# A change to a kernel

A Trainium2 kernel in Tile. Each change is traced through the code before it is run; then its result is given, and at the end why.

## The inputs

From the reference program:

~~~python
D_MODEL = 1024
BATCH = 1
SEQ = 512
DEPTH = 1
D_MIX = D_MODEL
D_ATTN = D_MIX // 2
D_LRU = D_MIX - D_ATTN
HEAD_DIM = 64
V_DIM = 2 * HEAD_DIM
N_ATTN_HEADS = D_ATTN // V_DIM
N_LRU_BLOCKS = 8
LRU_BLOCK = D_LRU // N_LRU_BLOCKS
CONV_WIDTH = 4
CONV_PAD = (CONV_WIDTH // 2, CONV_WIDTH - 1 - CONV_WIDTH // 2)
LRU_C = 8.0
MIX_IN = 3 * D_ATTN + 2 * D_LRU
D_FF = ((8 * D_MODEL // 3 + 127) // 128) * 128
ROPE_THETA = 10000.0
Q_BLOCK = 128
EPS = 1e-6
N_SUB = 3
_first_inputs = first_inputs
_narrow_inputs = first_inputs
DEPTH_2 = 2
GRID_W = 64
CTX_LEN = 256
N_Q_HEADS = 8
N_KV_HEADS = 2
Q_PER_KV = N_Q_HEADS // N_KV_HEADS
ATTN_WIDTH = N_Q_HEADS * HEAD_DIM
KV_WIDTH = N_KV_HEADS * HEAD_DIM
POOL_WINDOWS = (2, 4, 8, 16)
POOL_GROUP = 128
POOL_WIDTH = POOL_GROUP * len(POOL_WINDOWS)
SG_GROUPS = 4
SG_GROUP_WIDTH = 128
SG_CHUNK = 128
SG_WIDTH = SG_GROUPS * SG_GROUP_WIDTH
CONV_WIDTH_2 = 512
CONV_K = 3
EVEN_IN = ATTN_WIDTH + 2 * KV_WIDTH + POOL_WIDTH
TOP_K = 2
def setup_inputs(seed=0):
    out = dict(first_inputs(seed))
    for name, value in second_inputs(seed + 1).items():
        if name != "x":
            out[name + "_2"] = value
    return out
def setup_inputs(seed=0):
    import zlib
    import numpy as np
    out = dict(_drawn_inputs(seed))
    spreads = {}
    factors = {'ctx_2': 5.707,
     'q_gain_2': 8.0,
     'k_gain_2': 8.0,
     'sg_gain_2': 4.797,
     'router_g_b_2': 23.122,
     'router_e_b_2': 24.818,
     'sg_b_2': 3.463}
    for name, (base, spread) in spreads.items():
        noise = np.random.default_rng([zlib.crc32(name.encode()), seed]).standard_normal(out[name].shape)
        drawn = base * np.exp(spread * noise) if base else spread * noise
        out[name] = __import__('jax').numpy.asarray(drawn.astype(out[name].dtype))
    for name, factor in factors.items():
        out[name] = (out[name] * factor).astype(out[name].dtype)
    return out
~~~

## The kernel

This version passes the check below. Parts that the changes do not touch are left out, as marked.

~~~python
from contextlib import ExitStack
import numpy as np
import concourse.bass as bass
import concourse.tile as tile
from concourse import mybir
F32 = mybir.dt.float32
F32R = mybir.dt.float32r
BF16 = mybir.dt.bfloat16
FP16 = mybir.dt.float16
I32 = mybir.dt.int32
AF = mybir.ActivationFunctionType
OP = mybir.AluOpType
AX = mybir.AxisListType
PSUM = bass.MemoryType.PSUM
ET = mybir.EngineType
P = 128
D = 1024
S = 512
KD = D // P
EPS = 1e-6
DFF = 2816
NF = DFF // P
FF_PARTS = (6, 6, 5, 5)
NE = 16
NX = 3
NBLK = 23
BIGIDX = 1024.0
LAMBDA_INIT = 0.8 - 0.6 * float(np.exp(-0.3 * 0))
VEC = {}
_o = 0
for _n, _w in (
    ("b_ada", 72), ("norm_g", 48), ("mod_b", 96), ("n1g", 16), ("n2g", 16), ("conv_w", 16), ("conv_b", 4),
    ("lru_b", 16), ("lru_lam", 8), ("subln", 1), ("q_gain", 1), ("k_gain", 1), ("pool_scale", 4),
    ("conv2_w", 12), ("rbias", 2), ("invf", 1),
):
    VEC[_n] = (_o, _w)
    _o += _w
NVEC = _o
MAT = {n: i for i, n in enumerate(("ident", "perm1", "perm2", "bd64", "ones1024", "ones128"))}
MC = {}
_o = 0
for _n, _w in (("iota", 128), ("prio", 4), ("one16", 16), ("tok", 4)):
    MC[_n] = _o
    _o += _w
NMC = _o
def halves():
    return (slice(0, 256), slice(256, 512))
class Prog:
    def __init__(self, tc, A, ctx, nk4=27, nhf=10, nraw=3, nw=10, nmv=3):
        self.tc, self.nc, self.A = tc, tc.nc, A
        self.n = 0
        self.cp = ctx.enter_context(tc.tile_pool(name="cp", bufs=1))
        self.k4p = ctx.enter_context(tc.tile_pool(name="k4", bufs=nk4))
        self.rawp = ctx.enter_context(tc.tile_pool(name="raw", bufs=nraw))
        self.wp = ctx.enter_context(tc.tile_pool(name="w", bufs=nw))
        self.mvp = ctx.enter_context(tc.tile_pool(name="mv", bufs=nmv))
        self.hfp = ctx.enter_context(tc.tile_pool(name="hf", bufs=nhf))
        self.smp = ctx.enter_context(tc.tile_pool(name="sm", bufs=2))
        self.psp = ctx.enter_context(tc.tile_pool(name="ps", bufs=1, space=PSUM))
        self.dr = ctx.enter_context(tc.tile_pool(name="dr", bufs=1, space=bass.MemoryType.DRAM))
        self.bgq = []
    def nm(self, s):
        self.n += 1
        return f"{s}_{self.n}"
    def k4(self, dt=F32, s="k4"):
        return self.k4p.tile([P, 1024], dt, name=self.nm(s), tag="k4")
    def raw(self):
        return self.rawp.tile([P, 1024], F32, name=self.nm("raw"), tag="raw")
    def w(self):
        return self.wp.tile([P, 1024], F32R, name=self.nm("w"), tag="w")
    def aux(self, dt=F32, s="aux"):
        return self.mvp.tile([P, 1024], dt, name=self.nm(s), tag="mv")
    def hf(self, dt=F32, s="hf"):
        return self.hfp.tile([P, 256], dt, name=self.nm(s), tag="hf")
    def pg(self, dt=F32, s="pg"):
        return self.hfp.tile([P, 512], dt, name=self.nm(s), tag="pg", bufs=5)
    def sm(self, w, dt=F32, tag=None, bufs=2, p=P):
        return self.smp.tile([p, w], dt, name=self.nm("sm"), tag=tag or f"s{w}", bufs=bufs)
    def cst(self, w, dt=F32, s="c"):
        n = self.nm(s)
        return self.cp.tile([P, w], dt, name=n, tag=n)
    def psa(self, dt=F32):
        return self.psp.tile([P, 512], dt, name=self.nm("pa"), tag="pa", bufs=4)
    def psb(self, dt=F32):
        return self.psp.tile([P, 1024], dt, name=self.nm("pb"), tag="pb", bufs=2)
    def vec(self, name, i=0, n=1):
        o = VEC[name][0] + i
        return self.vecs[:, o:o + n]
    def mat(self, name):
        i = MAT[name]
        return self.mats[:, i * P:(i + 1) * P]
    def hilo(self, src, hi, lo):
        self.nc.scalar.copy(hi, src)
        self.nc.vector.tensor_sub(lo, src, hi.bitcast(F32))
    def mm3(self, p, wh, wl, xh, xl, start, stop):
        mm = self.nc.tensor.matmul
        mm(p, wh, xh, start=start, stop=False)
        mm(p, wh, xl, start=False, stop=False)
        mm(p, wl, xh, start=False, stop=stop)
    def wload(self, src, a, w):
        raw, hi, lo = self.raw(), self.w(), self.w()
        n = a * w
        dst = raw[:, :n]
        if a > 1:
            dst = dst.rearrange("p (a w) -> p a w", a=a)
        self.nc.sync.dma_start(dst, src)
        self.hilo(raw[:, :n], hi[:, :n], lo[:, :n])
        return hi, lo
    def wchunk(self, arr, i):
        return self.wload(arr[i], 1, arr.shape[-1])
    def setup(self):
        nc, A = self.nc, self.A
        self.x = []
        xt = [self.k4(F32, "x") for _ in range(4)]
        srep = self.k4(F32, "srep")
        nc.sync.dma_start(srep, A["c_rep"][0])
        self.s1 = srep
        nc.scalar.activation(srep, srep, AF.Silu)
        self.vecs = self.cst(NVEC)
        nc.sync.dma_start(self.vecs, A["vecs"])
        self.mats = self.cst(len(MAT) * P)
        nc.sync.dma_start(self.mats, A["mats"])
        for i in range(4):
            nc.sync.dma_start(xt[i], A["xT"][i])
        self.set_x(xt)
        self.xs = self.dr.tile([4, P, 1024], F32, name="xs", tag="xs")
        self.eps = self.cst(1)
        nc.vector.memset(self.eps, EPS)
    def set_x(self, tiles):
        self.xt = tiles
        self.x = [t[:, j * 512:(j + 1) * 512] for t in tiles for j in range(2)]
    def spill_x(self):
        for i, t in enumerate(self.xt):
            self.nc.sync.dma_start(self.xs[i], t)
        self.xt = self.x = None
    def load_x(self):
        tiles = [self.k4(F32, "x") for _ in range(4)]
        for i, t in enumerate(tiles):
            self.nc.sync.dma_start(t, self.xs[i])
        self.set_x(tiles)
    def mv_group(self, arr, g, outs, now=False):
        def step(m):
            def go():
                if now:
                    w = self.k4(F32, "mv")
                else:
                    w = self.aux()
                self.nc.sync.dma_start(w, arr[g * 8 + m])
                for i, (s, dst) in enumerate(outs):
                    last = i == len(outs) - 1
                    junk = w if last else self.k4(F32, "junk")
                    self.nc.vector.scalar_tensor_tensor(
                        junk, w, 1.0, s, op0=OP.mult, op1=OP.mult, accum_out=dst[:, m:m + 1])
            return go
        for m in range(8):
            if now:
                step(m)()
            else:
                self.bgq.append(step(m))
    def bg(self, n):
        for _ in range(min(n, len(self.bgq))):
            self.bgq.pop(0)()
    def bg_flush(self):
        self.bg(len(self.bgq))
    def queue(self, fn):
        self.bgq.append(fn)
    def gvec(self, s="gv"):
        return self.cst(8, F32, s)
    def rstd_into(self, out, t, m, ps, n):
        nc = self.nc
        nc.scalar.activation(out, ps, AF.Abs_reciprocal_sqrt, bias=self.eps[:, 0:1], scale=1.0)
        nc.vector.tensor_scalar(m, ps, EPS, -0.5, op0=OP.add, op1=OP.mult)
        nc.vector.tensor_mul(t, out, out)
        nc.vector.tensor_mul(t, t, m)
        nc.vector.scalar_tensor_tensor(out, t, 1.5, out, op0=OP.add, op1=OP.mult)
    def rstd_half(self, acc):
        p = self.psa()
        self.nc.tensor.matmul(p[:, :256], self.mat("ones1024"), acc, start=True, stop=True)
        r, t, m = self.hf(), self.hf(), self.hf()
        self.rstd_into(r, t, m, p[:, :256], 256)
        return r
    def sq_add(self, src, acc, first):
        nc = self.nc
        if first:
            nc.scalar.square(acc, src)
        else:
            s = self.hf()
            nc.scalar.square(s, src)
            nc.gpsimd.tensor_add(acc, acc, s)
    def prenorm(self, hs, acc, G, sh, h, x=None):
        nc = self.nc
        x = x or self.x
        r = self.rstd_half(acc)
        for k in range(KD):
            t = self.hf()
            nc.vector.tensor_mul(t, x[k][:, hs], r)
            if isinstance(h[k], tuple):
                hi, lo = h[k]
                nc.scalar.activation(hi[:, hs], t, AF.Identity, bias=sh[:, k:k + 1], scale=G[:, k:k + 1])
                nc.vector.tensor_scalar(t, t, G[:, k:k + 1], sh[:, k:k + 1], op0=OP.mult, op1=OP.add)
                nc.vector.tensor_sub(lo[:, hs], t, hi[:, hs].bitcast(F32))
            else:
                nc.vector.tensor_scalar(h[k][:, hs], t, G[:, k:k + 1], sh[:, k:k + 1], op0=OP.mult, op1=OP.add)
    def postnorm(self, hs, acc, y, Gp):
        nc = self.nc
        r = self.rstd_half(acc)
        acc2 = self.hf(F32, "acc")
        for m in range(KD):
            t = self.hf()
            nc.vector.tensor_mul(t, y[m][:, hs], r)
            xm = self.x[m][:, hs]
            nc.vector.scalar_tensor_tensor(xm, t, Gp[:, m:m + 1], xm, op0=OP.mult, op1=OP.add)
            self.sq_add(xm, acc2, m == 0)
        return acc2
    def alloc_split(self, n=KD):
        out = []
        for i in range(0, n, 2):
            a, b = self.k4(F32R, "hh"), self.k4(F32R, "hl")
            for j in range(2):
                if i + j < n:
                    out.append((a[:, j * 512:(j + 1) * 512], b[:, j * 512:(j + 1) * 512]))
        return out
    def alloc_f32(self, n=KD):
        out = []
        for i in range(0, n, 2):
            a = self.k4(F32, "pg")
            out += [a[:, 0:512], a[:, 512:1024]][:n - i]
        return out
    def ffn(self, h, win, wout, boundary, split=2, bg=0):
        nc = self.nc
        y = None
        f0 = 0
        for part, nf in enumerate(FF_PARTS):
            act = []
            fs = list(range(f0, f0 + nf))
            f0 += nf
            def gate_up(pair, at, cols, n):
                (gh, gl), (uh, ul) = pair
                pg, pu = self.psa(), self.psa()
                for p, wh, wl in ((pg, gh, gl), (pu, uh, ul)):
                    for k in range(KD):
                        ks = slice(k * P, (k + 1) * P)
                        self.mm3(p[:, :n], wh[:, ks], wl[:, ks], h[k][0][:, cols], h[k][1][:, cols], k == 0, k == KD - 1)
                ah, al = at[:, 0:512][:, cols], at[:, 512:1024][:, cols]
                sv = self.pg()[:, :n]
                nc.scalar.activation(sv, pg[:, :n], AF.Silu)
                nc.vector.tensor_mul(sv, sv, pu[:, :n])
                self.hilo(sv, ah, al)
            first = fs[:split] if part == 0 else []
            pairs = [(self.wchunk(win, 2 * f), self.wchunk(win, 2 * f + 1)) for f in first]
            act = [self.k4(F32R, "act") for f in first]
            for hs in halves() if first else ():
                for pr, at in zip(pairs, act):
                    gate_up(pr, at, hs, 256)
            self.bg(bg * len(first))
            for f in fs[len(first):]:
                at = self.k4(F32R, "act")
                act.append(at)
                gate_up((self.wchunk(win, 2 * f), self.wchunk(win, 2 * f + 1)), at, slice(0, 512), 512)
                self.bg(bg)
            last = part == len(FF_PARTS) - 1
            if y is None:
                y = self.alloc_f32()
            for hs in halves() if last else (slice(0, 512),):
                n = 256 if last else 512
                acc = self.hf(F32, "acc") if last else None
# ... lines 267 to 281 left out
    def proj(self, p, w, h, cols=slice(0, 512)):
        wh, wl = w
        for k in range(KD):
            ks = slice(k * P, (k + 1) * P)
            self.mm3(p, wh[:, ks], wl[:, ks], h[k][0][:, cols], h[k][1][:, cols], k == 0, k == KD - 1)
    def proj_tok(self, arr, i0, h):
        ps = [self.psb(), self.psb()]
        for i in range(4):
            wh, wl = self.wchunk(arr, i0 + i)
            for b in range(4):
                bs = slice(b * P, (b + 1) * P)
                p = ps[b // 2][:, (b % 2) * 512:(b % 2) * 512 + 512]
                for j in range(2):
                    k = 2 * i + j
                    ws = slice(j * 512, j * 512 + 512)
                    self.mm3(p, h[k][0][:, bs], h[k][1][:, bs], wh[:, ws], wl[:, ws], k == 0, k == KD - 1)
        return [ps[b // 2][:, (b % 2) * 512:(b % 2) * 512 + 512] for b in range(4)]
# ... lines 299 to 338 left out
    def rope(self, src, perm, cos, sin, hi, lo):
        nc = self.nc
        n = src.shape[-1]
        pp = self.psa()[:, :n]
        nc.tensor.matmul(pp, self.mat(perm), src, start=True, stop=True)
        t, u = self.pg()[:, :n], self.pg()[:, :n]
        nc.gpsimd.tensor_mul(t, src, cos)
        nc.vector.tensor_mul(u, pp, sin)
        nc.vector.tensor_add(t, t, u)
        self.hilo(t, hi, lo)
# ... lines 349 to 384 left out
    def lru_in(self, c, arr, h, w=None):
        A = self.k4(F32, "xc")
        p = self.psa()
        self.proj(p, w or self.wchunk(arr, c), h)
        self.nc.scalar.copy(A[:, 512:], p)
        return A
    def lru_chunk(self, c, A, wg, h, arr, iy, rec):
# ... lines 392 to 397 left out
        B = self.k4(F32R, "xcs")
        xh, xl = B[:, :512], B[:, 512:]
        self.hilo(xc, xh, xl)
        T = []
# ... lines 402 to 429 left out
        py = self.psa()
# ... lines 431 to 436 left out
        nc.vector.scalar_tensor_tensor(g, g, 1.0, py, op0=OP.add, op1=OP.mult)
        nc.vector.scalar_tensor_tensor(rec, tr[:, :512], 0.25, g, op0=OP.mult, op1=OP.mult)
    def diff_qk(self, hd, arr, h, cs):
        out = []
        for j in range(2):
            p = self.psa()
            self.proj(p, self.wchunk(arr, 12 + 2 * hd + j), h)
            s = self.pg()
            self.nc.scalar.copy(s, p)
            t = self.k4(F32R, "qk")
            self.rope(s, "perm1", cs[:, :512], cs[:, 512:], t[:, :512], t[:, 512:])
            out.append(t)
        return out
# ... lines 450 to 490 left out
    def mixer1(self, h, cs, evac, done):
        nc, A = self.nc, self.A
        arr = A["mix_in"]
        X = [self.k4(F32, "xc") for _ in range(2)]
# ... lines 495 to 524 left out
    def head_norm(self, ps, gain, n):
        nc = self.nc
        sq = self.pg()[:, :n]
        nc.scalar.square(sq, ps)
        pm = self.psa()[:, :n]
        nc.tensor.matmul(pm, self.mat("bd64"), sq, start=True, stop=True)
        r, t = self.pg()[:, :n], self.pg()[:, :n]
        self.rstd_into(r, t, sq, pm, n)
        nc.vector.scalar_tensor_tensor(t, ps, gain, r, op0=OP.mult, op1=OP.mult)
        return t
# ... lines 535 to 545 left out
        def put_v(p, n, blk):
            s = self.pg()[:, :n]
            nc.scalar.copy(s, p)
            pt = self.psa()[:, :n]
            for b in range(n // P):
                nc.tensor.transpose(pt[:, b * P:(b + 1) * P], s[:, b * P:(b + 1) * P], self.mat("ident"))
            o = slice(blk * P, blk * P + n)
            self.hilo(pt, vh[:, o], vl[:, o])
# ... lines 554 to 571 left out
        def project_q(c):
            p = self.psa()
            self.proj(p, self.wchunk(arr, 2 + c), h)
            q = self.k4(F32R, "q")
            self.rope(self.head_norm(p, self.vec("q_gain"), 512), "perm2", cos, sin, q[:, :512], q[:, 512:])
            return q
# ... lines 578 to 624 left out
    def pool_chunk(self, g, arr, h, pw, edge, out):
# ... lines 626 to 629 left out
        X = self.k4(F32, "px")
        T = [self.k4(F32, "py") for _ in range(min(g + 1, 2))]
# ... lines 632 to 648 left out
        py = self.psa()
# ... lines 650 to 719 left out
    def moe_consts(self):
# ... lines 721 to 732 left out
        self.ytab = self.dr.tile([NBLK * P, D], F32, name="ytab", tag="ytab")
        z = self.k4(F32, "z")
        nc.vector.memset(z, 0.0)
        for b in range(NE + NX, NBLK):
            nc.sync.dma_start(self.ytab[b * P:(b + 1) * P, :], z)
    def mcv(self, name, n):
        o = MC[name]
        return self.mc[:, o:o + n]
    def router_half(self, l, hs, h, L):
        nc = self.nc
        p = self.psa()
        for k in range(KD):
            nc.tensor.matmul(p[:20, :256], self.rw[l][:, k * 20:(k + 1) * 20], h[k][:, hs], start=k == 0, stop=k == KD - 1)
        nc.vector.tensor_scalar(L[:, hs], p[:20, :256], self.vec("rbias", l)[:20], None, op0=OP.add)
    def table_half(self, i, h, tab):
        nc = self.nc
        for b in (2 * i, 2 * i + 1):
            bs = slice(b * P, (b + 1) * P)
            pt = self.psb()
            for k in range(KD):
                nc.tensor.transpose(pt[:, k * P:(k + 1) * P], h[k][:, bs], self.mat("ident"))
            t = self.k4(F32, "ht")
            nc.scalar.copy(t[:, :512], pt[:, :512])
            nc.vector.tensor_copy(t[:, 512:], pt[:, 512:])
            nc.sync.dma_start(tab[bs, :], t)
    def route(self, L):
        nc = self.nc
        V = nc.vector
        tt = V.tensor_tensor
        sm = lambda w, s, dt=F32: self.sm(w, dt, tag="r_" + s, bufs=1)
        pt = self.psa()
        for b in range(4):
            nc.tensor.transpose(pt[:, b * 20:(b + 1) * 20], L[:, b * P:(b + 1) * P], self.mat("ident")[:20, :20])
        lg = sm(80, "lg")
        V.tensor_copy(lg, pt[:, :80])
        lg3 = lg.rearrange("p (b e) -> p b e", b=4)
        gl = lg3[:, :, 0:4]
        r4 = lambda t: t.rearrange("p (b e) -> p b e", b=4)
        u4 = lambda t: t.unsqueeze(2)
        bc = lambda t: t.unsqueeze(2).to_broadcast((P, 4, 4))
        prio = self.mcv("prio", 4).unsqueeze(1).to_broadcast((P, 4, 4))
        def first_max(x, m, oh, tmp):
            V.tensor_reduce(u4(m), x, axis=AX.X, op=OP.max)
            tt(r4(oh), x, bc(m), OP.is_ge)
            tt(r4(oh), r4(oh), prio, OP.mult)
            V.tensor_reduce(u4(tmp), r4(oh), axis=AX.X, op=OP.max)
            tt(r4(oh), r4(oh), bc(tmp), OP.is_equal)
        mg, ohg, tmp = sm(4, "mg"), sm(16, "ohg"), sm(4, "tmp")
        first_max(gl, mg, ohg, tmp)
        ex = sm(16, "ex")
        tt(r4(ex), gl, bc(mg), OP.subtract)
        nc.scalar.activation(ex, ex, AF.Exp)
        gp = sm(4, "gp")
        V.tensor_reduce(u4(gp), r4(ex), axis=AX.X, op=OP.add)
        es, t16 = sm(16, "es"), sm(16, "t16")
        for g in range(4):
            og = r4(ohg)[:, :, g:g + 1].to_broadcast((P, 4, 4))
            eg = lg3[:, :, 4 + 4 * g:8 + 4 * g]
            if g == 0:
                tt(r4(es), eg, og, OP.mult)
            else:
                tt(r4(t16), eg, og, OP.mult)
                tt(es, es, t16, OP.add)
        oh = [sm(16, "oh0"), sm(16, "oh1")]
        m = [sm(4, "m0"), sm(4, "m1")]
        first_max(r4(es), m[0], oh[0], tmp)
        V.scalar_tensor_tensor(es, oh[0], -1e30, es, op0=OP.mult, op1=OP.add)
        first_max(r4(es), m[1], oh[1], tmp)
        W = sm(8, "W" + str(self.layer))
        dd = sm(4, "dd")
        tt(dd, m[1], m[0], OP.subtract)
        nc.scalar.activation(dd, dd, AF.Exp)
        V.scalar_tensor_tensor(gp, dd, 1.0, gp, op0=OP.add, op1=OP.mult)
        V.reciprocal(W[:, 0:4], gp)
        tt(W[:, 4:8], W[:, 0:4], dd, OP.mult)
        E = sm(128, "E")
        E4 = E.rearrange("p (c b e) -> p c b e", c=2, b=4)
        for c in range(2):
            for g in range(4):
                tt(E4[:, c, :, 4 * g:4 * g + 4], r4(oh[c]), r4(ohg)[:, :, g:g + 1].to_broadcast((P, 4, 4)), OP.mult)
        Sb = sm(64, "Sb", BF16)
        tt(Sb, E[:, 0:64], E[:, 64:128], OP.add)
        pp = self.psa()
        for b in range(4):
            for a in range(b + 1):
                lhs = self.tri[:, 0:P] if a == b else self.tri[:, P:2 * P]
                nc.tensor.matmul(pp[:, b * 16:(b + 1) * 16], lhs, Sb[:, a * 16:(a + 1) * 16], start=a == 0, stop=a == b)
        pc = self.psa()
        for a in range(4):
            nc.tensor.matmul(pc[:, 0:16], self.tri[:, P:2 * P], Sb[:, a * 16:(a + 1) * 16], start=a == 0, stop=a == 3)
        pos = sm(64, "pos")
        V.tensor_copy(pos, pp[:, :64])
        ext, inc, xb = sm(16, "ext"), sm(16, "inc"), sm(16, "xb")
        V.tensor_scalar(ext, pc[:, :16], 128.0, None, op0=OP.is_gt)
        for t in (256.0, 384.0):
            V.scalar_tensor_tensor(ext, pc[:, :16], t, ext, op0=OP.is_gt, op1=OP.add)
        V.tensor_tensor_scan(inc, self.mcv("one16", 16), ext, 0.0, op0=OP.mult, op1=OP.add)
        tt(xb, inc, ext, OP.subtract)
        V.tensor_scalar(xb, xb, 15.0, None, op0=OP.add)
        t128 = sm(128, "t128")
        t3 = t128.rearrange("p (j e) -> p j e", j=8)
        e3 = E.rearrange("p (j e) -> p j e", j=8)
        P8, E8, X8 = sm(8, "P8"), sm(8, "E8"), sm(8, "X8")
        for c in range(2):
            tt(t128[:, c * 64:(c + 1) * 64], E[:, c * 64:(c + 1) * 64], pos, OP.mult)
        V.tensor_reduce(P8.unsqueeze(2), t3, axis=AX.X, op=OP.add)
        for dst, src in ((E8, self.mcv("iota", 16)), (X8, xb)):
            tt(t3, e3, src.unsqueeze(1).to_broadcast((P, 8, 16)), OP.mult)
            V.tensor_reduce(dst.unsqueeze(2), t3, axis=AX.X, op=OP.add)
        q, m8, blk, pm, slot = sm(8, "q"), sm(8, "m8"), sm(8, "blk"), sm(8, "pm"), sm(8, "slot")
        V.tensor_scalar(m8, P8, 128.0, None, op0=OP.is_ge)
        V.scalar_tensor_tensor(q, P8, 256.0, m8, op0=OP.is_ge, op1=OP.add)
        V.scalar_tensor_tensor(q, P8, 384.0, q, op0=OP.is_ge, op1=OP.add)
        V.scalar_tensor_tensor(pm, q, -128.0, P8, op0=OP.mult, op1=OP.add)
        tt(blk, X8, q, OP.add)
        tt(blk, blk, E8, OP.subtract)
        tt(blk, blk, m8, OP.mult)
        tt(blk, blk, E8, OP.add)
        V.scalar_tensor_tensor(slot, blk, 128.0, pm, op0=OP.mult, op1=OP.add)
        sloti = sm(8, "sloti" + str(self.layer), I32)
        V.tensor_copy(sloti, slot)
        pi = self.psa()
        for j in range(8):
            a = self.smp.tile([P, P], FP16, name=self.nm("oa"), tag="oa", bufs=3)
            bm = self.smp.tile([P, 24], FP16, name=self.nm("ob"), tag="ob", bufs=3)
            V.tensor_scalar(a, self.mcv("iota", P), pm[:, j:j + 1], None, op0=OP.is_equal)
            V.tensor_scalar(bm, self.mcv("iota", 24), blk[:, j:j + 1], self.mcv("tok", 4)[:, j % 4:j % 4 + 1],
                            op0=OP.is_equal, op1=OP.mult)
            nc.tensor.matmul(pi[:, :24], a, bm, start=j == 0, stop=j == 7)
        idx = sm(24, "idx" + str(self.layer), I32)
        V.tensor_scalar(idx, pi[:, :24], BIGIDX, 511.0, op0=OP.add, op1=OP.min)
        x7 = sm(7 * 16, "x7")
        x73 = x7.rearrange("p (j e) -> p j e", j=7)
        tt(x73, inc.unsqueeze(1).to_broadcast((P, 7, 16)), self.mcv("iota", 7).unsqueeze(2).to_broadcast((P, 7, 16)), OP.is_le)
        eid = sm(8, "eid")
        V.tensor_reduce(eid[:, 0:7].unsqueeze(2), x73, axis=AX.X, op=OP.add)
        V.tensor_scalar(eid[:, 0:7], eid[:, 0:7], 15.0, None, op0=OP.min)
        V.tensor_copy(eid[:, 7:8], inc[:, 15:16])
        eidi = sm(8, "eidi" + str(self.layer), I32)
        V.tensor_copy(eidi, eid)
        return W, sloti, idx, eidi
    def moe_weights(self, l, e, tiles):
        wg = self.A["moe_w"][l]
        out = []
        for i in tiles:
            src = wg[e, i] if isinstance(e, int) else wg[bass.ds(e, 1), i].rearrange("a p f -> p (a f)")
            raw = self.raw()
            hi, lo = (self.w(), self.w()) if i % 3 == 0 else (self.k4(F32R, "mwh"), self.k4(F32R, "mwl"))
            self.nc.sync.dma_start(raw, src)
            self.hilo(raw, hi, lo)
            out.append((hi, lo))
        return out
    def block_x(self, st):
        nc = self.nc
        xg = self.aux()
        nc.gpsimd.indirect_dma_start(out=xg, out_offset=None, in_=st["tab"],
                                     in_offset=bass.IndirectOffsetOnAxis(ap=st["idx"][:, st["blk"]:st["blk"] + 1], axis=0))
        pt = self.psb()
        for k in range(KD):
            ks = slice(k * P, (k + 1) * P)
            nc.tensor.transpose(pt[:, ks], xg[:, ks], self.mat("ident"))
        st["x"] = xh, xl = self.k4(F32R, "xh"), self.k4(F32R, "xl")
        self.hilo(pt, xh, xl)
    def block_in(self, st):
        nc = self.nc
        xh, xl = st["x"]
        wt = self.moe_weights(st["l"], st["e"], range(4))
        pg = self.psa()
        for k in range(KD):
            ks = slice(k * P, (k + 1) * P)
            wh, wl = wt[k // 2]
            ws = slice((k % 2) * 512, (k % 2) * 512 + 512)
            self.mm3(pg, xh[:, ks], xl[:, ks], wh[:, ws], wl[:, ws], k == 0, k == KD - 1)
        st["s"] = s = self.hf()
        nc.scalar.activation(s, pg[:, :256], AF.Silu)
        nc.vector.tensor_mul(s, s, pg[:, 256:512])
    def block_out(self, st):
        nc = self.nc
        s, blk = st["s"], st["blk"]
        wt = self.moe_weights(st["l"], st["e"], (4, 5))
        pa = self.psa()
        for c in range(2):
            cs = slice(c * P, (c + 1) * P)
            nc.tensor.transpose(pa[:, cs], s[:, cs], self.mat("ident"))
        ah, al = self.hf(F32R, "ah"), self.hf(F32R, "al")
        self.hilo(pa[:, :256], ah, al)
        py = self.psb()
        for n in range(2):
            ns = slice(n * 512, n * 512 + 512)
            for c in range(2):
                cs = slice(c * P, (c + 1) * P)
                wh, wl = wt[c]
                self.mm3(py[:, ns], ah[:, cs], al[:, cs], wh[:, ns], wl[:, ns], c == 0, c == 1)
        y = self.k4(F32, "ye")
        nc.scalar.copy(y[:, :512], py[:, :512])
        nc.vector.tensor_copy(y[:, 512:], py[:, 512:])
        nc.sync.dma_start(self.ytab[blk * P:(blk + 1) * P, :], y)
    def blocks(self, sts):
        for i in range(len(sts) + 2):
            if i < len(sts):
                self.block_x(sts[i])
            if 0 <= i - 1 < len(sts):
                self.block_in(sts[i - 1])
            if 0 <= i - 2:
                self.block_out(sts[i - 2])
    def moe(self, l, routed, tab, g2, done):
        nc = self.nc
        W, slot, idx, eid = routed
        ytab = self.ytab
        block = lambda j, e: {"l": l, "blk": j, "e": e, "idx": idx, "tab": tab}
        dyn = lambda j: nc.sync.value_load(eid[0:1, j:j + 1], min_val=0, max_val=15)
        nx = nc.values_load(eid[0:1, 7:8], min_val=0, max_val=7)
        self.blocks([block(e, e) for e in range(NE)] + [block(NE + j, dyn(j)) for j in range(NX)])
        self.tc.no_sync_barrier()
        with self.tc.If(nx > NX):
            self.blocks([block(NE + j, dyn(j)) for j in range(NX, 4)])
        self.tc.no_sync_barrier()
        for i, hs in enumerate(halves()):
            acc = self.hf(F32, "acc")
            for b in (2 * i, 2 * i + 1):
                bs = slice(b * P, (b + 1) * P)
                ys = []
                for c in range(2):
                    t = self.k4(F32, "yc")
                    j = c * 4 + b
                    nc.gpsimd.indirect_dma_start(out=t, out_offset=None, in_=ytab,
                                                 in_offset=bass.IndirectOffsetOnAxis(ap=slot[:, j:j + 1], axis=0))
                    ys.append(t)
                nc.vector.tensor_scalar(ys[0], ys[0], W[:, b:b + 1], None, op0=OP.mult)
                nc.vector.scalar_tensor_tensor(ys[0], ys[1], W[:, 4 + b:5 + b], ys[0], op0=OP.mult, op1=OP.add)
                pt = self.psb()
                for k in range(KD):
                    ks = slice(k * P, (k + 1) * P)
                    nc.tensor.transpose(pt[:, ks], ys[0][:, ks], self.mat("ident"))
                for k in range(KD):
                    xk = self.x[k][:, bs]
                    nc.vector.scalar_tensor_tensor(xk, pt[:, k * P:(k + 1) * P], g2[:, k:k + 1], xk, op0=OP.mult, op1=OP.add)
            if done is not None:
                for k in range(KD):
                    self.sq_add(self.x[k][:, hs], acc, k == 0)
                done(hs, acc)
def program(tc, A, stop=None):
    nc = tc.nc
    with ExitStack() as ctx:
        K = Prog(tc, A, ctx)
        K.setup()
        def finish():
            for k in range(KD):
                nc.sync.dma_start(A["out"][k], K.x[k])
        ada = [K.gvec("ada") for _ in range(9)]
        for g in (1, 0):
            K.mv_group(A["w_ada"], g, [(K.s1, ada[g])], now=True)
        sh1, G1, Gp1 = ([K.gvec("ad") for _ in range(3)] for _ in range(3))
        def pre_vecs(j):
            nc.vector.tensor_add(sh1[j], ada[3 * j], K.vec("b_ada", 24 * j, 8))
            nc.vector.tensor_add(G1[j], ada[3 * j + 1], K.vec("b_ada", 24 * j + 8, 8))
            nc.vector.scalar_tensor_tensor(G1[j], G1[j], 1.0, K.vec("norm_g", 16 * j, 8), op0=OP.add, op1=OP.mult)
        def post_vecs(j, w):
            nc.vector.tensor_add(Gp1[j], ada[3 * j + 2], K.vec("b_ada", 24 * j + 16, 8))
            nc.vector.scalar_tensor_tensor(Gp1[j], Gp1[j], w, K.vec("norm_g", 16 * j + 8, 8), op0=OP.mult, op1=OP.mult)
        pre_vecs(0)
        K.mv_group(A["w_ada"], 2, [(K.s1, ada[2])])
        K.queue(lambda: post_vecs(0, 0.5))
        for j in (1, 2):
            for g in (1, 0):
                K.mv_group(A["w_ada"], 3 * j + g, [(K.s1, ada[3 * j + g])])
            K.queue(lambda j=j: pre_vecs(j))
            K.mv_group(A["w_ada"], 3 * j + 2, [(K.s1, ada[3 * j + 2])])
            K.queue(lambda j=j: post_vecs(j, 1.0 if j == 1 else 0.5))
        def first_h(src, hv, hs_list, G, sh):
            for hs in hs_list:
                acc = K.hf(F32, "acc")
                for k in range(KD):
                    K.sq_add(src[k][:, hs], acc, k == 0)
                K.prenorm(hs, acc, G, sh, hv, src)
        h = K.alloc_split()
        first_h(K.x, h, halves(), G1[0], sh1[0])
        class To:
            def __init__(self, G, sh, split=True, extra=None):
                self.h, self.G, self.sh, self.split, self.extra = None, G, sh, split, extra
            def __call__(self, hs, acc):
                if self.h is None:
                    self.h = K.alloc_split() if self.split else K.alloc_f32()
                K.prenorm(hs, acc, self.G, self.sh, self.h)
                if self.extra:
                    self.extra(hs, self.h)
        def post_boundary(j, nxt):
            def go(hs, acc, y):
                acc2 = K.postnorm(hs, acc, y, Gp1[j])
                if nxt is not None:
                    nxt(hs, acc2)
            return go
        ffw = lambda n: (A[n + "_in"], [A[f"{n}_out{i}"] for i in range(len(FF_PARTS))])
        to = To(G1[1], sh1[1])
        cs = [None]
        def pre_mixer1():
            cs[0] = K.rope_tables()
            K.softplus4()
            K.diff_lambda()
        K.queue(pre_mixer1)
        K.ffn(h, *ffw("ffn1"), post_boundary(0, to if stop != "ffn1" else None), bg=4)
        K.bg_flush()
        if stop == "ffn1":
            return finish()
        y1 = K.alloc_f32
        st = {}
        def evac1(m, hs, py, acc):
            if "y" not in st:
                st["y"] = K.alloc_f32()
            nc.scalar.copy(st["y"][m][:, hs], py)
            K.sq_add(py, acc, m == 0)
        to2 = To(G1[2], sh1[2])
        pb = post_boundary(1, to2 if stop != "mix1" else None)
        K.mixer1(to.h, cs[0], evac1, lambda hs, acc: pb(hs, acc, st["y"]))
        if stop == "mix1":
            return finish()
        s2, s3 = K.k4(F32, "s2"), K.k4(F32, "s3")
        for t, i in ((s2, 1), (s3, 2)):
            nc.sync.dma_start(t, A["c_rep"][i])
            nc.scalar.activation(t, t, AF.Silu)
        mod = [[K.gvec("mod") for _ in range(6)] for _ in range(2)]
        G2 = [[K.gvec("G2") for _ in range(2)] for _ in range(2)]
        cmod = [K.gvec("cm") for _ in range(2)]
        Gc = K.gvec("Gc")
        def mod_vecs(l, i):
            for g in range(3 * i, 3 * i + 3):
                nc.vector.tensor_add(mod[l][g], mod[l][g], K.vec("mod_b", 48 * l + 8 * g, 8))
            gn = K.vec(("n1g", "n2g")[i], 8 * l, 8)
            nc.vector.scalar_tensor_tensor(G2[l][i], mod[l][3 * i + 1], 1.0, gn, op0=OP.add, op1=OP.mult)
        def ctx_vecs():
            for g in range(2):
                nc.vector.tensor_add(cmod[g], cmod[g], K.vec("mod_b", 8 * g, 8))
            nc.vector.scalar_tensor_tensor(Gc, cmod[1], 1.0, K.vec("n1g", 0, 8), op0=OP.add, op1=OP.mult)
        for l in range(2):
            for g in range(6):
                outs = [(s2, mod[l][g])]
                if l == 0 and g < 2:
                    outs = [(s3, cmod[g])] + outs
                K.mv_group(A["mod_w"][l], g, outs)
                if g == 2 and l == 0:
                    K.queue(ctx_vecs)
                if g % 3 == 2:
                    K.queue(lambda l=l, i=g // 3: mod_vecs(l, i))
        if stop == "ffn2":
            K.bgq = []
            to3 = None
        else:
            to3 = To(G2[0][0], mod[0][0])
        K.queue(K.moe_consts)
        K.ffn(to2.h, *ffw("ffn2"), post_boundary(2, to3), bg=5)
        K.bg_flush()
        if stop == "ffn2":
            return finish()
        h = to3.h
        for l in range(2):
            K.layer = l
            g1, g2 = mod[l][2], mod[l][5]
            def evac2(m, hs, py, acc):
                xm = K.x[m][:, hs]
                nc.vector.scalar_tensor_tensor(xm, py, g1[:, m:m + 1], xm, op0=OP.mult, op1=OP.add)
                K.sq_add(xm, acc, m == 0)
            tab = K.dr.tile([S, D], F32, name=f"tab{l}", tag=f"tab{l}")
            L = K.hfp.tile([20, S], F32, name=f"L{l}", tag="pg", bufs=5)
            def routing(hs, hv):
                K.router_half(l, hs, hv, L)
                K.table_half(hs.start // 256, hv, tab)
            to_moe = To(G2[l][1], mod[l][3], split=False, extra=routing)
            if l == 0:
                ct = [K.k4(F32, "ctx") for _ in range(2)]
                xc, hc = [], []
                cp = [(K.k4(F32R, "hch"), K.k4(F32R, "hcl")) for _ in range(2)]
                for i in range(2):
                    nc.sync.dma_start(ct[i], A["ctxT"][i])
                    for j in range(4):
                        js = slice(j * 256, (j + 1) * 256)
                        xc.append(ct[i][:, js])
                        hc.append((cp[i][0][:, js], cp[i][1][:, js]))
                first_h(xc, hc, (slice(0, 256),), Gc, cmod[0])
                K.even_mixer(h, hc, evac2, to_moe if stop != "mixL0" else (lambda hs, acc: None))
            else:
                K.odd_mixer(h, evac2, to_moe if stop != "mixL1" else (lambda hs, acc: None))
            if stop == f"mixL{l}":
                return finish()
            routed = K.route(L)
            to_next = To(G2[1][0], mod[1][0]) if l == 0 and stop != "moe0" else None
            K.moe(l, routed, tab, g2, to_next)
            if stop == f"moe{l}":
                return finish()
            if l == 0:
                h = to_next.h
        finish()
def _fm(w):
    k, n = w.shape
    return np.ascontiguousarray(w.reshape(k // P, P, n // P, P).transpose(2, 1, 0, 3).reshape(n // P, P, k))
def _tok(w):
    return w.reshape(4, 2, P, 512).transpose(0, 2, 1, 3).reshape(4, P, 1024)
def _cols(v):
    return np.asarray(v).reshape(-1, P).T
def _ffn_layout(w_in, w_out, pre, out):
    g = _fm(w_in[:, :DFF])
    u = _fm(w_in[:, DFF:])
    out[pre + "_in"] = np.stack([g, u], 1).reshape(2 * NF, P, D)
    f0 = 0
    for i, n in enumerate(FF_PARTS):
        out[f"{pre}_out{i}"] = _fm(w_out[f0 * P:(f0 + n) * P])
        f0 += n
def constants():
    m = {n: np.zeros((P, P), np.float32) for n in MAT}
    i = np.arange(P)
    m["ident"][i, i] = 1.0
    for p in range(P):
        d = p % 64
        if d < 32:
            m["perm1"][p + 32, p] = -1.0
        else:
            m["perm1"][p - 32, p] = 1.0
# ... lines 1149 to 1181 left out
def layout(i):
# ... lines 1183 to 1189 left out
    def put(name, a):
        o, w = VEC[name]
        v[:, o:o + w] = a
# ... lines 1193 to 1202 left out
    put("q_gain", np.tile(i["q_gain_2"].reshape(64, 1), (2, 1)))
    put("k_gain", np.tile(i["k_gain_2"].reshape(64, 1), (2, 1)))
# ... lines 1205 to 1246 left out
    out["router_w"] = rw.reshape(2, KD, P, 20).transpose(0, 2, 1, 3).reshape(2, P, 160)
    gu = np.concatenate([i["w_gate_2"], i["w_up_2"]], 3).reshape(2, NE, 4, 2, P, 512).transpose(0, 1, 2, 4, 3, 5)
    dn = i["w_down_2"].reshape(2, NE, 2, P, D)
    out["moe_w"] = np.concatenate([gu.reshape(2, NE, 4, P, 1024), dn], 2)
    return {k: np.ascontiguousarray(a) for k, a in out.items()}
OUT_SHAPE = (KD, P, S)
def kernel(**inputs):
# ... lines 1254 to 1258 left out
    for name, a in arrays.items():
        ins["in_" + name] = a
        A[name] = nc.dram_tensor("in_" + name, a.shape, mybir.dt.from_np(a.dtype), kind="ExternalInput").ap()
    A["out"] = nc.dram_tensor("out", OUT_SHAPE, F32, kind="ExternalOutput").ap()
    with tile.TileContext(nc) as tc:
        program(tc, A)
    r = run(nc, [ins], core_ids=[0])
# ... lines 1266 to 1268 left out
~~~

## The check

Each version is built for the chip and then run in the instruction-level simulator with its race detector on. The run must end, and the outputs must be finite and agree with the reference within bounds. A version can fail by a data race, a semaphore race, a deadlock, NaN or inf, wrong values, a read of memory that it has not written, or a refusal by the build. The simulator fills memory that was never written with NaN and refuses most reads of bytes that still belong to an earlier tile. Tile gives a tile its slot at its first write; tiles of one tag take their slots in the order in which the code first writes them, while other ready work may be reordered; a deadlock over slots is found when the kernel is built.

## Change 1, to the kernel above

~~~diff
--- before.py
+++ after.py
@@ -945,7 +945,8 @@
         self.blocks([block(e, e) for e in range(NE)] + [block(NE + j, dyn(j)) for j in range(NX)])
         self.tc.no_sync_barrier()
         with self.tc.If(nx > NX):
-            self.blocks([block(NE + j, dyn(j)) for j in range(NX, 4)])
+            for j in range(NX, 7):
+                self.blocks([block(NE + j, dyn(j))])
         self.tc.no_sync_barrier()
         for i, hs in enumerate(halves()):
             acc = self.hf(F32, "acc")
~~~

### Trace

1. The diff has one hunk, in `moe`, inside `with self.tc.If(nx > NX)`. One `self.blocks` call holding the single block j = 3 becomes four calls, for j = 3, 4, 5, 6. Touched: `eid` columns 3..6, `idx` columns 19..22, `ytab` rows 2432..2943, tags mv, k4, raw, w, hf, pa and pb, and sync registers from `dyn(j)`.

2. Trips. `range(NX, 7)` with NX = 3 gives j = 3, 4, 5, 6, so `NE + j` = 19, 20, 21, 22. The old code ran only 19. Each `blocks([st])` has `range(3)`: i = 0 runs `block_x`; i = 1 runs `block_in(sts[0])`, while `block_x` is skipped because 1 < 1 is false; i = 2 runs `block_out(sts[0])`. Every block therefore gets x, in and out in that order, and `st["x"]` and `st["s"]` are set before use.

3. Are all columns of `eid` written for j = 4..6? `V.tensor_reduce(eid[:, 0:7].unsqueeze(2), x73, ...)` writes 0..6, followed by `V.tensor_scalar(eid[:, 0:7], ..., 15.0, None, op0=OP.min)`; column 7 comes from `inc`. `V.tensor_copy(eidi, eid)` copies all eight. Values are counts of at most 16, clamped to 15, so `min_val=0, max_val=15` holds even for unused extras, and `wg[bass.ds(e, 1), i]` stays within 16 experts.

4. Does `idx` cover columns 20..22? `idx = sm(24, ...)` is written whole from `pi[:, :24]`, which the eight matmuls fill with `bm` of width 24. For an extra block without tokens every product is 0, so the index is min(0 + 1024, 511) = 511, a valid row of `tab` (S = 512). The gather reads written, finite data, and all downstream values stay finite.

5. Does `ytab` hold block 22? Its shape is `[NBLK * P, D]` = 2944 rows; `22 * 128 .. 23 * 128` ends exactly at 2944. Rows 19..22 are zeroed in `moe_consts`, whose printed lines loop over `range(NE + NX, NBLK)`; other parts of that function are left out. The new stores come after those zero stores in program order, on a Tile DRAM tile, whose WAW dependencies Tile tracks. A DMA queue alone would not order them, but semaphores for such dependencies are generated.

6. Can the extra stores spoil a needed row? A slot is `blk * 128 + pm`, where `blk` is E8 or `X8 + q`; with `xb = inc - ext + 15` and q ≥ 1, the first extra is block 16. Each extra block number belongs to one expert, and `eid[j]` counts experts with `inc <= j`, which is that owner. For j = 3 with inc reaching 4, the same expert is picked as before. Blocks 20..22 now hold real results if tokens overflow that far, or values no slot names. Previously they held zeros; no used result becomes worse.

7. Does the combining gather wait? `nc.gpsimd.indirect_dma_start(out=t, ..., in_=ytab, ...)` takes the whole of `ytab` as source, so its tracked RAW dependency includes all four new stores; the second `no_sync_barrier()` remains after the If.

8. Slots. Each block's `block_in` takes weights i = 0, 3 from w (4 tiles) and i = 1, 2 from k4 (4 tiles); `block_out` takes i = 4, 5 from k4 (4 tiles), plus xh, xl and ye. That is 11 k4 tiles at most for one block, beside four of x: 15 of 27, before older tiles are released. Could four blocks back to back deadlock? Every tile is consumed in its own block, with no holder spanning two calls, so a next block waits only on finished accessors. The main call overlaps three blocks at once with the same tags and is denser. mv has 3 slots, one used per block; pb has 2, for `pt` then `py`; pa has 4.

9. PSUM groups: each `self.mm3` chain opens with start at k == 0 or c == 0, and `py[:, ns]` is one 2 KiB bank per n, so no second group clears another's bits. The transposes into `pt` do not accumulate.

10. Registers and scope. `dyn(j)` is now issued on sync inside the If between blocks; each value is used only by that block's six weight loads. `eidi` has a layer-tagged slot with no later writer in this layer. The loop name `j` shadows nothing: `dyn` and `block` take parameters, and the later `j = c * 4 + b` reassigns it. Register allocation is automatic, and the uses are sequential; the Trainium skill does not say how many registers exist.

11. When nx ≤ 3 the body is skipped, as in the old code. When nx > 3 it does a superset of the old work. The riskiest new access is `ytab` block 22 together with `idx` column 22, closed by `NBLK = 23` and `idx = sm(24, ...)`. Forecast: it passes.

Verdict before the run: it passes the check (chance of passing: 93 in 100).

### Result

The version deadlocked.

~~~text
DeadlockException: Deadlock detected!
Tile xh_2858_13967 (needed by I-13944, BassTileConditionalBlock from kernel.py::947) is waiting for a slot of tag 'k4' of pool 'k4' (bufs=27); only 4 of that tag's slots are held (by x_2129_11030, x_2130_11031, x_2131_11032, x_2132_11033), but this control-flow block can't start until as many are free as its body uses.
If the tiles on a line above must be live at the same time, raise bufs= for their tag or give some of them another tag.
  line 1264, in kernel: with tile.TileContext(nc) as tc:
~~~

## Trying a fix

The message names `xh`, needed by the conditional block at line 947, and tag k4: 27 slots, 4 held by the `x` tiles, so 23 are free. The If cannot start until the slots its body uses are free. One expert block writes eleven k4 tiles: `xh`, `xl`, four weight tiles for i = 1, 2, four for i = 4, 5, and `ye`. The old body needed 11. `for j in range(NX, 7):` inside the If makes 44, which reaches all 27 slots even with reuse. Step 8 counted only one block's live tiles. The held `x` tiles are needed after the If, so waiting frees nothing. A repair can bound each conditional body to at most 23. More bufs would cost SBUF; one If per extra block restores 11 and still handles all four.

~~~diff
--- before.py
+++ after.py
@@ -945,8 +945,8 @@
         self.blocks([block(e, e) for e in range(NE)] + [block(NE + j, dyn(j)) for j in range(NX)])
         self.tc.no_sync_barrier()
-        with self.tc.If(nx > NX):
-            for j in range(NX, 7):
+        for j in range(NX, 7):
+            with self.tc.If(nx > j):
                 self.blocks([block(NE + j, dyn(j))])
-        self.tc.no_sync_barrier()
+            self.tc.no_sync_barrier()
         for i, hs in enumerate(halves()):
             acc = self.hf(F32, "acc")
~~~

Each If body now has the 11 k4 tiles of the body that passed, beside 4 held: 15 of 27. The other tags also return to their one-block counts. Extra j is used exactly when `nx > j`, so a skipped block leaves only zeros that no slot names. The new risk is four Ifs per layer with `nx` live across them, plus their registers and branches; each keeps the barrier on both sides, as before. A pass is likely. Chance of passing: 90 in 100.

The patched version passed the check.

The run confirms that four Ifs of one block each can be ordered and pass; the patched version was not run on a chip. It cures the fault for the check and keeps all four extra blocks, but gives up their sharing of one unit. That a skipped block "leaves only zeros" is false for layer 1: `ytab` is zeroed once, so layer 0's results may remain, though no slot names them.

## Why change 1 failed

The wait rule comes from the build's message. What protected these lines before was a body of one block. The count is likely capped at `bufs`: one block already creates six `raw` tiles against `nraw=3` and passes, yet the capped demand of four blocks still exceeds what is free.

On a chip. The build stops while the instructions are being ordered, so no program exists and nothing reaches a chip.

The trace in hindsight. Step 8 went wrong. Its figures for one block are right. It then assumed that "a next block waits only on finished accessors", so that slots would return between the four calls. That holds for straight-line code, and the comparison with the denser main call fails for the same reason: that call lies outside the If.

A Tile If is scheduled as one discrete unit, so its body has to be counted as a whole, over all trips of `range(NX, 7)`. The precise start condition comes from the message, but the tile counts were all printed. The bounds, index and `ytab` steps, 3 to 6, recount correctly, and the patched version, which runs the same blocks in an If each, does not contradict them; whether its check took any of the branches is not shown.

To carry over. When a change adds unrolled work inside a Tile `If`, count each tag's tiles over the whole body, likely up to `bufs` at most, and compare with `bufs` less the tiles that stay live across the If and that its body does not use; reuse between trips does not count unless the code reuses the same tile objects.
